# A change to a kernel

A Trainium2 kernel in Tile. Each change is traced through the code before it is run; then its result is given, and at the end why.

## The reference

~~~python
import jax, jax.numpy as jnp
from jax import lax
import numpy as np
D_MODEL = 1024
BATCH = 1
SEQ = 1024
DEPTH = 2
HEAD_DIM = 64
GRID_W = 64
D_FOURIER = D_MODEL // 4
D_LRU = 3 * D_MODEL // 8
D_NA = D_MODEL - D_FOURIER - D_LRU
D_MIX = D_FOURIER + D_LRU + D_NA
N_FOURIER_GROUPS = D_FOURIER // HEAD_DIM
N_LRU_HEADS = D_LRU // HEAD_DIM
N_NA_HEADS = D_NA // HEAD_DIM
D_IN = D_FOURIER + 2 * D_LRU + 3 * D_NA
CONV_W = 4
CONV_PAD_LEFT = 2
CONV_PAD_RIGHT = CONV_W - 1 - CONV_PAD_LEFT
LRU_C = 8.0
NA_KH = 8
NA_KW = 16
D_FF = -(-(8 * D_MODEL) // (3 * 256)) * 256
N_MOD = 6
EPS = 1e-6
kernel_name = "hybrid_fnet_rglru_natten_encoder"
def rms_norm(x, g):
    xf = x.astype(jnp.float32)
    y = xf * lax.rsqrt(jnp.mean(xf * xf, axis=-1, keepdims=True) + EPS)
    return (y * g.astype(jnp.float32)).astype(x.dtype)
def modulate(h, shift, scale):
    return h * (1 + scale[:, None, :]) + shift[:, None, :]
def fourier_mix(u, w_map):
    B, S, _ = u.shape
    ug = u.astype(jnp.float32).reshape(B, S, N_FOURIER_GROUPS, HEAD_DIM)
    f = jnp.real(jnp.fft.fft2(ug, axes=(1, 3), norm="ortho")).astype(u.dtype)
    y = jnp.einsum('bsgd,gde->bsge', f, w_map)
    return y.reshape(B, S, D_FOURIER)
def centred_depthwise_conv(u, w, b):
    S = u.shape[1]
    up = jnp.pad(u, ((0, 0), (CONV_PAD_LEFT, CONV_PAD_RIGHT), (0, 0)))
    y = sum(w[k] * up[:, k:k + S, :] for k in range(CONV_W))
    return y + b
def _linear_recurrence_combine(left, right):
    a_l, b_l = left
    a_r, b_r = right
    return a_l * a_r, a_r * b_l + b_r
def rg_lru_direction(u, w_a, b_a, w_x, b_x, lam, reverse):
    B, S, _ = u.shape
    uh = u.reshape(B, S, N_LRU_HEADS, HEAD_DIM)
    ra = jnp.einsum('bshd,hde->bshe', uh, w_a).reshape(B, S, D_LRU) + b_a
    rx = jnp.einsum('bshd,hde->bshe', uh, w_x).reshape(B, S, D_LRU) + b_x
    r = jax.nn.sigmoid(ra.astype(jnp.float32))
    i = jax.nn.sigmoid(rx.astype(jnp.float32))
    log_a = -LRU_C * r * jax.nn.softplus(-lam.astype(jnp.float32))
    a = jnp.exp(log_a)
    bterm = jnp.sqrt(-jnp.expm1(2.0 * log_a)) * (i * u.astype(jnp.float32))
    _, h = lax.associative_scan(_linear_recurrence_combine, (a, bterm), axis=1, reverse=reverse)
    return h
def neighbourhood_attention(q, k, v, rpb):
    B, S, H, dh = q.shape
    rows = S // GRID_W
    kh = min(NA_KH, rows)
    kw = NA_KW
    qg = q.reshape(B, rows, GRID_W, H, dh) * (HEAD_DIM ** -0.5)
    kg = k.reshape(B, rows, GRID_W, H, dh)
    vg = v.reshape(B, rows, GRID_W, H, dh)
    row_start = jnp.clip(jnp.arange(rows) - kh // 2, 0, rows - kh)
    cols = jnp.arange(GRID_W)
    col_start = jnp.clip(cols - kw // 2, 0, GRID_W - kw)
    col_idx = col_start[:, None] + jnp.arange(kw)[None, :]
    dc = col_idx - cols[:, None] + (NA_KW - 1)
    bias_c = rpb[:, :, dc]
    def one_row(r):
        rs = row_start[r]
        k_band = lax.dynamic_slice_in_dim(kg, rs, kh, axis=1)
        v_band = lax.dynamic_slice_in_dim(vg, rs, kh, axis=1)
        k_win = k_band[:, :, col_idx]
        v_win = v_band[:, :, col_idx]
        q_row = lax.dynamic_index_in_dim(qg, r, axis=1, keepdims=False)
        s = jnp.einsum('bqhd,brqkhd->bhqrk', q_row, k_win)
        dr = rs + jnp.arange(kh) - r + (NA_KH - 1)
        bias = jnp.transpose(bias_c[:, dr], (0, 2, 1, 3))
        s = s.astype(jnp.float32) + bias.astype(jnp.float32)
        p = jax.nn.softmax(s.reshape(B, H, GRID_W, kh * kw), axis=-1)
        p = p.reshape(B, H, GRID_W, kh, kw).astype(v.dtype)
        return jnp.einsum('bhqrk,brqkhd->bqhd', p, v_win)
    out = lax.map(one_row, jnp.arange(rows, dtype=jnp.int32))
    return jnp.transpose(out, (1, 0, 2, 3, 4)).reshape(B, S, H * dh)
def setup_inputs(seed: int = 0) -> dict:
    key = jax.random.key(seed)
    ks = jax.random.split(key, 24)
    f32 = jnp.float32
    def nrm(k, shape, scale):
        return jax.random.normal(k, shape, f32) * scale
    u = jax.random.uniform(ks[12], (DEPTH, 2, D_LRU), f32, minval=0.9, maxval=0.999)
    s = u ** (1.0 / LRU_C)
    lam = jnp.log(s) - jnp.log1p(-s)
    return {
        "x": nrm(ks[0], (BATCH, SEQ, D_MODEL), 1.0),
        "c": nrm(ks[1], (BATCH, D_MODEL), 1.0),
        "w_ada": nrm(ks[2], (DEPTH, D_MODEL, N_MOD * D_MODEL), 0.5 * D_MODEL ** -0.5),
        "b_ada": nrm(ks[3], (DEPTH, N_MOD * D_MODEL), 0.02),
        "g_mix": 1.0 + nrm(ks[4], (DEPTH, D_MODEL), 0.02),
        "g_ffn": 1.0 + nrm(ks[5], (DEPTH, D_MODEL), 0.02),
        "w_in": nrm(ks[6], (DEPTH, D_MODEL, D_IN), D_MODEL ** -0.5),
        "w_fourier": nrm(ks[7], (DEPTH, N_FOURIER_GROUPS, HEAD_DIM, HEAD_DIM), HEAD_DIM ** -0.5),
        "conv_w": nrm(ks[8], (DEPTH, CONV_W, D_LRU), 0.5),
        "conv_b": nrm(ks[9], (DEPTH, D_LRU), 0.02),
        "lru_w_a": nrm(ks[10], (DEPTH, 2, N_LRU_HEADS, HEAD_DIM, HEAD_DIM), HEAD_DIM ** -0.5),
        "lru_b_a": nrm(ks[11], (DEPTH, 2, D_LRU), 0.02),
        "lru_w_x": nrm(ks[13], (DEPTH, 2, N_LRU_HEADS, HEAD_DIM, HEAD_DIM), HEAD_DIM ** -0.5),
        "lru_b_x": nrm(ks[14], (DEPTH, 2, D_LRU), 0.02),
        "lru_lambda": lam,
        "na_rpb": nrm(ks[15], (DEPTH, N_NA_HEADS, 2 * NA_KH - 1, 2 * NA_KW - 1), 0.1),
        "w_out": nrm(ks[16], (DEPTH, D_MIX, D_MODEL), D_MIX ** -0.5),
        "w_ffn_gate": nrm(ks[17], (DEPTH, D_MODEL, D_FF), D_MODEL ** -0.5),
        "w_ffn_up": nrm(ks[18], (DEPTH, D_MODEL, D_FF), D_MODEL ** -0.5),
        "w_ffn_down": nrm(ks[19], (DEPTH, D_FF, D_MODEL), D_FF ** -0.5),
        "g_final": 1.0 + nrm(ks[20], (D_MODEL,), 0.02),
    }
def reference(x, c, w_ada, b_ada, g_mix, g_ffn, w_in, w_fourier, conv_w, conv_b,
              lru_w_a, lru_b_a, lru_w_x, lru_b_x, lru_lambda, na_rpb, w_out,
              w_ffn_gate, w_ffn_up, w_ffn_down, g_final):
    B, S, _ = x.shape
    c_act = jax.nn.silu(c)
    o1 = D_FOURIER
    o2 = o1 + D_LRU
    o3 = o2 + D_LRU
    o4 = o3 + D_NA
    o5 = o4 + D_NA
    for l in range(DEPTH):
        mod = c_act @ w_ada[l] + b_ada[l]
        sh1, sc1, gt1, sh2, sc2, gt2 = jnp.split(mod, N_MOD, axis=-1)
        h = modulate(rms_norm(x, g_mix[l]), sh1, sc1)
        p = h @ w_in[l]
        p_f, p_x, p_g = p[..., :o1], p[..., o1:o2], p[..., o2:o3]
        q = p[..., o3:o4].reshape(B, S, N_NA_HEADS, HEAD_DIM)
        k = p[..., o4:o5].reshape(B, S, N_NA_HEADS, HEAD_DIM)
        v = p[..., o5:].reshape(B, S, N_NA_HEADS, HEAD_DIM)
        y_f = fourier_mix(p_f, w_fourier[l])
        u = centred_depthwise_conv(p_x, conv_w[l], conv_b[l])
        h_fwd = rg_lru_direction(u, lru_w_a[l, 0], lru_b_a[l, 0], lru_w_x[l, 0],
                                 lru_b_x[l, 0], lru_lambda[l, 0], reverse=False)
        h_bwd = rg_lru_direction(u, lru_w_a[l, 1], lru_b_a[l, 1], lru_w_x[l, 1],
                                 lru_b_x[l, 1], lru_lambda[l, 1], reverse=True)
        y_l = jax.nn.gelu(p_g) * (h_fwd + h_bwd).astype(p_g.dtype)
        y_n = neighbourhood_attention(q, k, v, na_rpb[l])
        y = jnp.concatenate([y_f, y_l, y_n], axis=-1) @ w_out[l]
        x = x + gt1[:, None, :] * y
        h = modulate(rms_norm(x, g_ffn[l]), sh2, sc2)
        f = (jax.nn.silu(h @ w_ffn_gate[l]) * (h @ w_ffn_up[l])) @ w_ffn_down[l]
        x = x + gt2[:, None, :] * f
    return rms_norm(x, g_final)
_drawn_inputs = setup_inputs
def setup_inputs(seed=0):
    import zlib
    import numpy as np
    out = dict(_drawn_inputs(seed))
    spreads = {}
    factors = {'g_mix': 4.521,
     'g_ffn': 7.461,
     'lru_b_a': 8.0,
     'lru_b_x': 8.0,
     'na_rpb': 8.0,
     'g_final': 2.909}
    for name, (base, spread) in spreads.items():
        noise = np.random.default_rng([zlib.crc32(name.encode()), seed]).standard_normal(out[name].shape)
        drawn = base * np.exp(spread * noise) if base else spread * noise
        out[name] = __import__('jax').numpy.asarray(drawn.astype(out[name].dtype))
    for name, factor in factors.items():
        out[name] = (out[name] * factor).astype(out[name].dtype)
    return out
~~~

## The kernel

This version passes the check below. Parts that the changes do not touch are left out, as marked.

~~~python
import numpy as np
import concourse.bass as bass
import concourse.tile as tile
from concourse import mybir
F32 = mybir.dt.float32
F32R = mybir.dt.float32r
AF = mybir.ActivationFunctionType
ALU = mybir.AluOpType
P = 128
S = 1024
D = 1024
HALF = 512
DEPTH = 2
GW = 64
ROWS = 16
NFF = 22
FF_GROUPS = [(0, 8), (8, 15), (15, 22)]
NEG = -1.0e30
EPS = 1e-6
U = 1024
CONST = 900
T_F, T_X, T_G, T_Q, T_K = 0, 2, 5, 8, 11
V_GMIX, V_GFFN, V_CW, V_CB, V_BA, V_BX, V_LAM, V_ADA, V_N = 0, 8, 16, 28, 31, 37, 43, 49, 97
NS = ((0, 512), (512, 512))
FILL = (0, 1, 0, 1, 1, 1, 1)
TAIL = ((0, 512), (512, 256), (768, 256))
class Ring:
    def __init__(self, items):
        self.items = list(items)
        self.i = 0
    def __call__(self):
        r = self.items[self.i % len(self.items)]
        self.i += 1
        return r
def key_pairs(rp):
    if rp < 2:
        return 0, 4
    if rp > 5:
        return 4, 4
    return rp - 2, 5
class Trunk:
    def __init__(self, tc, sb, ps, dr, I, out):
        self.tc, self.nc, self.I, self.out = tc, tc.nc, I, out
        self.FA = sb.tile([P, 15 * U + CONST], F32, name="plain")
        self.RA = sb.tile([P, 20 * U], F32R, name="rounded")
        self.PS = ps.tile([P, 8, 512], F32, name="psum")
        self.xs = dr.tile([8, P, S], F32, name="xspill")
# ... lines 48 to 58 left out
    def f(self, off, n, p0=0, p1=P):
        return self.FA[p0:p1, off:off + n]
    def const(self, n):
        o = self.cptr
        self.cptr += n
        assert self.cptr <= 15 * U + CONST
        return o
    def bank(self, b, n=512, p0=0, p1=P):
        return self.PS[p0:p1, b, :n]
    def x(self, k, n):
        c0, w = n
        return self.f(self.X0 + k * U + c0, w)
    def y(self, j, c0=0, n=S, p0=0, p1=P):
        return self.f(self.X0 + j * U + c0, n, p0, p1)
    def h(self, k, n, lo):
        o = (8 * lo + k) * U + n[0]
        return self.RA[:, o:o + n[1]]
    def mm(self, out, lhsT, rhs, start, stop):
        self.nc.tensor.matmul(out=out, lhsT=lhsT, rhs=rhs, start=start, stop=stop)
    def mm3(self, out, lh, ll, rh, rl, start, stop):
        self.mm(out, lh, rh, start, False)
        self.mm(out, lh, rl, False, False)
        self.mm(out, ll, rh, False, stop)
    def act(self, out, in_, func, **kw):
        self.nc.scalar.activation(out=out, in_=in_, func=func, **kw)
    def tt(self, out, a, b, op):
        self.nc.vector.tensor_tensor(out=out, in0=a, in1=b, op=op)
    def stt(self, out, a, s, b, op0, op1):
        self.nc.vector.scalar_tensor_tensor(out=out, in0=a, scalar=s, in1=b, op0=op0, op1=op1)
    def ts(self, out, a, s1, op0, s2=None, op1=None):
        kw = {} if op1 is None else dict(op1=op1)
        self.nc.vector.tensor_scalar(out=out, in0=a, scalar1=s1, scalar2=s2, op0=op0, **kw)
    def split(self, src, hi, lo):
        self.act(hi, src, AF.Copy)
        self.tt(lo, src, hi.bitcast(F32), ALU.subtract)
    def w_load(self, src, n):
        def go():
            raw, o = self.f(self.WR(), n), self.WH()
            hi, lo = self.RA[:, o:o + n], self.RA[:, o + U:o + U + n]
            self.nc.sync.dma_start(out=raw, in_=src)
            self.split(raw, hi, lo)
            return hi, lo
        return go
    def fetch(self):
        self.nxt = next(self.stream, None)
        if self.nxt is not None:
            self.nxtw = self.nxt[0]()
    def pull(self):
        fn, w = self.nxt[1], self.nxtw
        self.fetch()
        self.bg(self.bgn)
        yield from fn(w)
    def run(self, njobs):
        for _ in range(njobs):
            for _ in self.pull():
                pass
    def run_with(self, njobs, side, every):
        i = 0
        for _ in range(njobs):
            for _ in self.pull():
                i += 1
                if i % every == 0:
                    next(side, None)
    def pieces(self, njobs):
        for _ in range(njobs):
            yield from self.pull()
    def setup(self):
        nc = self.nc
        self.vec = self.const(2 * V_N + 8)
        self.ident = self.const(P)
        self.ones = self.const(P)
        self.mod = [self.const(48) for _ in range(DEPTH)]
        self.coef = [self.const(16) for _ in range(DEPTH)]
        self.lam8 = [self.const(12) for _ in range(DEPTH)]
        self.tiny = self.const(36)
        self.st = Ring(self.const(4) for _ in range(12))
        nc.scalar.dma_start(out=self.f(self.T0 + 3 * U, U, 0, 1), in_=self.I["c"])
        nc.scalar.dma_start(out=self.f(self.vec, 2 * V_N + 8), in_=self.I["vecs"])
        nc.scalar.dma_start(out=self.f(self.ident, P), in_=self.I["ident"])
        nc.vector.memset(self.f(self.ones, P), 1.0)
        self.epsc = self.const(1)
        self.dg3 = self.const(P)
        nc.vector.memset(self.f(self.epsc, 1), EPS)
        row = self.f(self.T0 + 3 * U, U, 0, 1)
        self.act(row, row, AF.Silu)
        for i in range(2):
            self.mm(self.bank(i), self.f(self.ones, P, 0, 1), row[:, i * HALF:(i + 1) * HALF], True, True)
    def spread_c(self):
        self.nc.vector.tensor_copy(out=self.f(self.M0, U).rearrange("p (a b) -> p a b", a=2), in_=self.PS[:, 0:2, :])
    def v(self, l, j, n=1):
        return self.f(self.vec + l * V_N + j, n)
    def softplus(self, l):
        lam = self.v(l, V_LAM, 6)
        t = [self.f(self.tiny + 6 * i, 6) for i in range(6)]
        o = self.lam8[l]
        self.ts(t[0], lam, -1.0, ALU.mult)
        self.tt(t[1], lam, t[0], ALU.max)
        self.act(t[2], t[1], AF.Exp, scale=-1.0)
        self.ts(t[3], t[2], 2.0, ALU.add)
        self.nc.vector.reciprocal(out=t[3], in_=t[3])
        self.tt(t[2], t[2], t[3], ALU.mult)
        self.tt(t[3], t[2], t[2], ALU.mult)
        self.ts(t[4], t[3], 1.0 / 19, ALU.mult, 1.0 / 17, ALU.add)
        for q in (15, 13, 11, 9, 7, 5, 3, 1):
            self.tt(t[4], t[4], t[3], ALU.mult)
            self.ts(t[4], t[4], 1.0 / q, ALU.add)
        self.tt(t[4], t[4], t[2], ALU.mult)
        self.ts(t[0], t[0], 0.0, ALU.max)
        self.stt(t[4], t[4], 2.0, t[0], ALU.mult, ALU.add)
        self.ts(self.f(o, 6), t[4], 8.0, ALU.mult)
        self.ts(self.f(o + 6, 6), t[4], -8.0, ALU.mult)
    def mod_coef(self, l, which):
        sc = self.f(self.mod[l] + (8 if which == 0 else 32), 8)
        g = self.v(l, V_GMIX if which == 0 else V_GFFN, 8)
        self.stt(self.f(self.coef[l] + 8 * which, 8), sc, 1.0, g, ALU.add, ALU.mult)
    def matvec(self, raw, l, col):
        self.nc.vector.tensor_tensor_reduce(out=raw, in0=raw, in1=self.f(self.M0, U), op0=ALU.mult, op1=ALU.add,
                                            scale=1.0, scalar=0.0, accum_out=self.f(self.mod[l] + col, 1))
    def mod_steps(self, seq):
        raw = self.f(self.M0 + U, U)
        todo = [(l, c, j) for l, c in seq for j in range(8 * c, 8 * c + 8)]
        for i, (l, c, j) in enumerate(todo):
            self.nc.sync.dma_start(out=raw, in_=self.I["ada"][l, j])
            yield
            self.matvec(raw, l, j)
            if j % 8 == 7:
                m = self.f(self.mod[l] + 8 * c, 8)
                self.tt(m, m, self.v(l, V_ADA + 8 * c, 8), ALU.add)
    def bg(self, n):
        for _ in range(n):
            if self.steps is not None and next(self.steps, 0) == 0:
                self.steps = None
    def bg_all(self):
        while self.steps is not None:
            self.bg(1)
    def sumsq(self, n, k, acc, s, eng):
        if k == 0:
            self.act(acc, self.x(k, n), AF.Square)
        else:
            self.act(s, self.x(k, n), AF.Square)
            eng.tensor_tensor(out=acc, in0=acc, in1=s, op=ALU.add)
    def rstd(self, n, acc, ss, bank):
        for k in range(8):
            self.sumsq(n, k, acc, ss[k % 2], self.nc.vector)
        yield
        self.rstd_end(n, acc, bank)
    def rstd_end(self, n, acc, bank):
        b = self.bank(bank, n[1])
        self.mm(b, self.f(self.ones, P), acc, True, True)
        self.act(acc, b, AF.Sqrt, scale=1.0 / D, bias=self.f(self.epsc, 1))
        self.nc.vector.reciprocal(out=acc, in_=acc)
    def h_tile(self, l, which, n, k, t, rs):
        self.tt(t, self.x(k, n), rs, ALU.mult)
        self.h_act(l, which, n, k, t)()
    def h_act(self, l, which, n, k, t):
        hi, lo = self.h(k, n, 0), self.h(k, n, 1)
        kw = dict(scale=self.f(self.coef[l] + 8 * which + k, 1), bias=self.f(self.mod[l] + 24 * which + k, 1))
        self.act(hi, t, AF.Identity, **kw)
        self.act(t, t, AF.Identity, **kw)
        return lambda: self.tt(lo, t, hi.bitcast(F32), ALU.subtract)
    def norm(self, l, which, n, bank):
        acc = self.f(self.T0 + n[0], HALF)
        ts = [self.f(self.T0 + HALF * i, HALF) for i in (2, 3)]
        yield from self.rstd(n, acc, ts, bank)
        for k in range(8):
            self.h_tile(l, which, n, k, ts[k % 2], acc)
        yield
    def proj(self, w, n, bank, evac):
        b = self.bank(bank)
        for k in range(8):
            c = slice(k * P, k * P + P)
            self.mm3(b, w[0][:, c], w[1][:, c], self.h(k, n, 0), self.h(k, n, 1), k == 0, k == 7)
            if k == 7:
                evac(b)
            yield
    def jobs(self):
        for l in range(DEPTH):
            yield from self.mix_jobs(l)
            yield from self.ffn_jobs(l)
    def w_in_job(self, l, t, ns, banks, evac):
        def fn(w):
            for n in ns:
                yield from self.proj(w, n, banks(), lambda b, n=n: evac(t, n, b))
        return self.w_load(self.I["w_in"][l, t], U), fn
    def mix_jobs(self, l):
        job = lambda t, ns: self.w_in_job(l, t, ns, self.ps_mm, self.evac_tile)
        if l:
            for n in NS:
                for t in (T_X, T_X + 1, T_X + 2, T_G):
                    yield job(t, (n,))
            for t in (T_G + 1, T_G + 2):
                yield job(t, NS)
        for t in (T_F, T_F + 1)[l == 0:]:
            yield job(t, NS)
        yield from self.v_jobs(l)
        qk = lambda t, s, bk: self.w_in_job(l, t, NS, bk, self.qk_evac(s))
        yield qk(T_Q, 0.125, self.ps_mm)
        yield from self.dft_jobs(l)
        yield qk(T_K, 1.0, self.ps_mm)
        for pr in (1, 2):
            yield qk(T_Q + pr, 0.125, Ring([0]))
            yield qk(T_K + pr, 1.0, Ring([0]))
        yield from self.w_out_jobs(l)
    def evac_tile(self, t, n, b):
        j = t if t < T_X else (t + 3 if t < T_G else t - 3)
        self.act(self.y(j, *n), b, AF.Copy)
    def start(self):
        nc, l = self.nc, 0
        A, B = NS
        xq = iter([(n, k) for n in NS for k in range(8)])
        def load_x(cnt):
            for _ in range(cnt):
                n, k = next(xq)
                nc.sync.dma_start(out=self.x(k, n), in_=self.I["xT"][k, :, n[0]:n[0] + n[1]])
        tiles = (T_X, T_X + 1, T_X + 2, T_G, T_G + 1, T_G + 2, T_F)
        NT = len(tiles)
        NW = NT * P
        with self.tc.tile_pool(name="start", bufs=1) as pool:
            WT = pool.tile([P, 12 * NW], F32R, name="startw")
            AT = pool.tile([P, 5 * U + HALF], F32, name="starta")
            raws = Ring([AT[:, i * U:(i + 1) * U] for i in range(5)] + [self.f(self.M0 + U, U)])
            sq = AT[:, 5 * U:5 * U + HALF]
            wts = []
            acc, accb = [self.f(self.T0 + HALF * i, HALF) for i in range(2)]
            ts = [self.f(self.T0 + HALF * i, HALF) for i in (2, 3)]
            tb = [AT[:, i * HALF:(i + 1) * HALF] for i in range(4)]
            b1 = self.f(self.tiny, 8)
            def fetch(k):
                raw = self.f(self.WR(), NW)
                nc.sync.dma_start(out=raw, in_=self.I["w_in0"][k])
                rs = [raws() for _ in range(2)]
                for i in range(2):
                    nc.sync.dma_start(out=rs[i], in_=self.I["ada"][0, 8 * (1 - i) + k])
                return rs, raw
            def split_w(k):
                if k < 2:
                    o = self.WH.items[k]
                    hi, lo = self.RA[:, o:o + NW], self.RA[:, o + NW:o + 2 * NW]
                else:
                    o = (k - 2) * 2 * NW
                    hi, lo = WT[:, o:o + NW], WT[:, o + NW:o + 2 * NW]
                wts.append((hi, lo))
                self.split(got[k][1], hi, lo)
            def coef(k):
                rs = got[k][0]
                self.matvec(rs[0], 0, 8 + k)
                self.matvec(rs[1], 0, k)
                self.stt(self.f(self.coef[0] + k, 1), self.f(self.mod[0] + 8 + k, 1), b1[:, k:k + 1],
                         self.v(0, V_GMIX + k, 1), ALU.add, ALU.mult)
                m = self.f(self.mod[0] + k, 1)
                self.tt(m, m, self.v(0, V_ADA + k, 1), ALU.add)
            def mult(n, k, t, rs, eng):
                eng.tensor_tensor(out=t, in0=self.x(k, n), in1=rs, op=ALU.mult)
            def prods(n, k, i, b):
                hi, lo = wts[k]
                c = slice(i * P, i * P + P)
                self.mm3(self.bank(b), hi[:, c], lo[:, c], self.h(k, n, 0), self.h(k, n, 1), k == 0, k == 7)
                if k == 7:
                    self.evac_tile(tiles[i], n, self.bank(b))
            with self.tc.manual_schedule(engines={mybir.EngineType.DVE, mybir.EngineType.Activation,
                                                  mybir.EngineType.Pool}):
                load_x(8)
                got = [fetch(0), fetch(1)]
                load_x(4)
                got.append(fetch(2))
                load_x(4)
                for q in range(8):
                    self.sumsq(A, q, acc, ts[q % 2], nc.vector)
                    if q == 3:
                        self.spread_c()
                self.ts(b1, self.v(0, V_ADA + 8, 8), 1.0, ALU.add)
                split_w(0)
                coef(0)
                self.rstd_end(A, acc, 7)
                mult(A, 0, ts[0], acc, nc.vector)
                for k in range(10):
                    if k < 7:
                        mult(A, k + 1, ts[(k + 1) % 2], acc, nc.gpsimd)
                    if k < 8:
                        lo = self.h_act(0, 0, A, k, ts[k % 2])
                        if k < 7:
                            split_w(k + 1)
                        lo()
                        if k < 5:
                            got.append(fetch(k + 3))
                        if k < 7:
                            coef(k + 1)
                    if 2 <= k < 6:
                        for q in (2 * k - 4, 2 * k - 3):
                            self.sumsq(B, q, accb, sq, nc.gpsimd)
                    if k == 9:
                        for q in range(3):
                            mult(B, q, tb[q % 4], accb, nc.gpsimd)
                            self.h_act(0, 0, B, q, tb[q % 4])()
                    if k >= 2:
                        for i in range(NT):
                            prods(A, k - 2, i, i)
                    if k == 7:
                        self.rstd_end(B, accb, 7)
                for q in range(3, 8):
                    mult(B, q, tb[q % 4], accb, nc.gpsimd)
                    self.h_act(0, 0, B, q, tb[q % 4])()
            self.steps = self.mod_steps([(0, 2), (0, 4), (0, 3)])
            for k in range(8):
                for i in range(2):
                    prods(B, k, i, (7, 0)[i])
            self.softplus(0)
            self.softplus(1)
            for i in range(2, NT - 2):
                for k in range(8):
                    prods(B, k, i, i - 1)
            for k in range(8):
                if k == 2:
                    self.fetch()
                for i in range(NT - 2, NT):
                    prods(B, k, i, i - 1)
    def lru_conv(self, l, j):
        px = self.y(5 + j)
        u = self.f(self.T0 + (j % 2) * U, S)
        cw = lambda k: self.v(l, V_CW + k * 3 + j, 1)
        self.act(u, px, AF.Identity, scale=cw(2), bias=self.v(l, V_CB + j, 1))
        for k, s in ((0, -2), (1, -1), (3, 1)):
            a, b = max(0, -s), S - max(0, s)
            self.stt(u[:, a:b], px[:, a + s:b + s], cw(k), u[:, a:b], ALU.mult, ALU.add)
        return u
    def lru(self, l, RT, FT):
        nc = self.nc
        R = lambda i, c0, n: RT[:, i * U + c0:i * U + c0 + n]
        F = lambda i: FT[:, i * U:(i + 1) * U]
        banks = Ring([2, 4])
        for j in range(3):
            u = self.lru_conv(l, j)
            raw = self.f(self.WR(), HALF)
            nc.sync.dma_start(out=raw, in_=self.I["lru_w"][l, j])
            self.split(raw, R(2, 0, HALF), R(2, HALF, HALF))
            self.split(u, R(0, 0, S), R(1, 0, S))
            yield
            for d in range(2):
                for q in range(2):
                    b0 = banks()
                    w = (2 * d + q) * P
                    for n in NS:
                        self.mm3(self.bank(b0 + n[0] // HALF), R(2, w, P), R(2, HALF + w, P),
                                 R(0, *n), R(1, *n), True, True)
                    self.act(F(2 * d + q).rearrange("p (a b) -> p a b", a=2), self.PS[:, b0:b0 + 2, :], AF.Sigmoid,
                             bias=self.v(l, (V_BX if q else V_BA) + 3 * d + j, 1))
                    if d == 0 or q == 0:
                        yield
            for d in range(2):
                nc.gpsimd.tensor_tensor(out=F(2 * d + 1), in0=F(2 * d + 1), in1=u, op=ALU.mult)
            for d in range(2):
                self.act(F(4 + d), F(2 * d), AF.Tanh, scale=self.f(self.lam8[l] + 3 * d + j, 1))
            for d in range(2):
                self.act(F(2 * d), F(2 * d), AF.Exp, scale=self.f(self.lam8[l] + 6 + 3 * d + j, 1))
            sq = F(6)
            for d in range(2):
                self.act(sq, F(2 * d), AF.Square)
                self.stt(F(4 + d), sq, 1.0, F(4 + d), ALU.add, ALU.mult)
            for d in range(2):
                self.act(F(4 + d), F(4 + d), AF.Sqrt)
            for d in range(2):
                a, i, t = F(2 * d), F(2 * d + 1), F(4 + d)
                self.tt(i, i, t, ALU.mult)
                if d:
                    a, i, t = a[:, ::-1], i[:, ::-1], t[:, ::-1]
                nc.vector.tensor_tensor_scan(out=t, data0=a, data1=i, initial=0.0, op0=ALU.mult, op1=ALU.add)
            self.tt(self.y(5 + j), F(4), F(5), ALU.add)
    def lru_end(self):
        for j in range(3):
            self.act(self.y(2 + j), self.y(2 + j), AF.Gelu_apprx_tanh)
            self.tt(self.y(2 + j), self.y(2 + j), self.y(5 + j), ALU.mult)
    def v_jobs(self, l):
        banks = [6, 7, 0, 1]
        for n in NS:
            for kp in range(4):
                def fn(w, n=n, kp=kp):
                    for kk in range(2):
                        k = 2 * kp + kk
                        o = slice(kk * 384, kk * 384 + 384)
                        for c in range(4):
                            cc = slice(c * P, c * P + P)
                            self.mm3(self.bank(banks[c], 384), self.h(k, n, 0)[:, cc], self.h(k, n, 1)[:, cc],
                                     w[0][:, o], w[1][:, o], k == 0, k == 7)
                            if k == 7:
                                v0 = (4 * (n[0] // HALF) + c) * 768
                                self.split(self.bank(banks[c], 384), self.V[:, v0:v0 + 384],
                                           self.V[:, v0 + 384:v0 + 768])
                            yield
                yield self.w_load(self.I["wv"][l, kp], 768), fn
    def fourier_z(self, l, ZT, CT, pool):
        nc = self.nc
        self.ZT = ZT
        self.CT = CT
        alt = CT[0:1, 0:HALF]
        cs = self.X0 + 7 * U
        nc.scalar.dma_start(out=self.f(cs, 2 * P), in_=self.I["chan"])
        nc.gpsimd.dma_start(out=alt, in_=self.I["alt"])
        self.fst = [self.st() for _ in range(2)]
        bds = []
        for t in range(2):
# ... lines 459 to 461 left out
            bd = cs + 256 * (1 + t)
            bds.append(bd)
            nc.vector.memset(self.f(bd, 2 * P), 0.0)
            ue, uo = self.f(self.T0 + t * U, HALF), self.f(self.T0 + t * U + HALF, HALF)
            nc.vector.tensor_copy(out=ue[:, 0:1], in_=u[:, 0:1])
            nc.vector.memset(uo[:, 0:1], 0.0)
            rev = u[:, S - 1:HALF:-1]
            self.tt(ue[:, 1:], u[:, 1:HALF], rev, ALU.add)
            self.tt(uo[:, 1:], u[:, 1:HALF], rev, ALU.subtract)
            st = self.fst[t]
            for i in range(2):
                nc.vector.tensor_reduce(out=self.f(st + i, 1), in_=u[:, i::2], axis=mybir.AxisListType.X,
                                        op=ALU.add)
            self.tt(self.f(st, 1), self.f(st, 1), self.f(st + 1, 1), ALU.subtract)
        yield
        for t in range(2):
# ... lines 478 to 480 left out
            for i in range(2):
                for e in range(2):
                    p0, p1 = 64 * e, 64 * e + 64
                    nc.vector.tensor_copy(out=self.f(bd + i * P + 64 * e, 64, p0, p1),
                                          in_=self.PS[p0:p1, 2 + t, i * 64:i * 64 + 64])
        yield
        for t in range(2):
# ... lines 488 to 500 left out
            self.split(self.PS[0:1, b, 0:P], CT[0:1, z5:z5 + P], CT[0:1, z5 + P:z5 + 2 * P])
            nc.vector.tensor_copy(out=self.f(st + 1, 1), in_=self.PS[:, b, P:P + 1])
            yield
    def dft_jobs(self, l):
        banks = [[4, 5], [6, 7]]
        for c in range(4):
            def fn(w, c=c):
                for t in range(2):
# ... lines 509 to 514 left out
                    if c == 3:
                        A, B = [self.bank(x) for x in banks[t]]
# ... lines 517 to 523 left out
                        self.tt(y[:, S - 1:HALF:-1], A[:, 1:], tmp[:, 1:], ALU.add)
                        self.nc.vector.tensor_copy(out=y[:, HALF:HALF + 1], in_=self.f(self.fst[t] + 1, 1))
            yield self.w_load(self.I["dft"][c], U), fn
    def qk_evac(self, scale):
        st = {}
        def evac(t, n, b):
            if n[0] == 0:
                self.qk[t] = st[t] = self.QK()
            o = st[t] + n[0]
            hi, lo = self.QT[:, o:o + n[1]], self.QT[:, o + U:o + U + n[1]]
            self.act(hi, b, AF.Copy, scale=scale)
            self.stt(lo, b, scale, hi.bitcast(F32), ALU.mult, ALU.subtract)
        return evac
    def attention_setup(self, RT, FT):
        self.RT = RT
        self.PT = Ring(U * i for i in range(2))
        self.BI = Ring([self.T0, self.T0 + 1536])
        o = self.T0 + 3072
        self.pfree = [(FT[:, i * 640:(i + 1) * 640], self.f(o + 640 + i * P, P)) for i in range(3)]
        self.pfree.append((self.f(o, 640), self.f(self.dg3, P)))
        self.SB = Ring([2, 4])
        self.TB = Ring([6, 7])
        self.bias = {}
    def bias_load(self, l, head):
        if head < 6 and head not in self.bias:
            self.bias[head] = self.BI()
            self.nc.scalar.dma_start(out=self.f(self.bias[head], 1536), in_=self.I["bias"][l, head])
# ... lines 551 to 564 left out
    def softmax(self, head, rp, sps):
# ... lines 566 to 574 left out
        a = 1 if nk == 4 else 2
        nc.vector.tensor_tensor_reduce(
            out=pt.rearrange("p (a b) -> p a b", a=a), in0=sps,
            in1=self.f(bo, n).rearrange("p (a b) -> p a b", a=a),
            op0=ALU.add, op1=ALU.max, scale=1.0, scalar=-3.0e38, accum_out=sc(0))
        self.ts(sc(1), sc(0), -1.0, ALU.mult)
        self.act(pt, pt, AF.Exp, bias=sc(1), accum_out=sc(2))
        nc.vector.reciprocal(out=sc(3), in_=sc(2))
        self.ts(dg, self.f(self.ident, P), sc(3), ALU.mult)
        return kp0, nk, pt, dg, slot
    def transposes(self, units, kp):
        tb = self.TB()
        us = [i for i, u in enumerate(units) if u[0] <= kp < u[0] + u[1]]
        a, b = us[0] * P, (us[-1] + 1) * P
        for i in us:
            k0, nk, pt, dg, _ = units[i]
            self.mm(self.PS[:, tb, i * P:i * P + P], pt[:, (kp - k0) * P:(kp - k0 + 1) * P], dg, True, True)
        po = self.PT()
        ph, pl = self.RT[:, po:po + b - a], self.RT[:, po + HALF:po + HALF + b - a]
        self.split(self.PS[:, tb, a:b], ph, pl)
        return a, b, ph, pl
    def attention(self, l, fill):
# ... lines 597 to 599 left out
        for gi, (head, grp) in enumerate(groups):
# ... lines 601 to 617 left out
            for idx, kp in enumerate(order):
                a, b, ph, pl = tr
                for i in range(4):
                    if last[i] == idx:
                        self.pfree.append(units[i][4])
                if idx + 1 < 6:
                    tr = self.transposes(units, order[idx + 1])
                    for i in range(4):
                        if last[i] == idx + 1:
                            self.pfree.append(units[i][4])
                            last[i] = -1
                if not hold:
# ... lines 630 to 632 left out
                    while rps and len(pend) < 2:
                        rp = rps.pop(0)
                        pend.append((rp, self.scores(nxt[0], rp)))
                    while pend and self.pfree:
                        rp, sps = pend.pop(0)
# ... lines 638 to 644 left out
            while nxt and (rps or pend):
                if hold:
                    fill(gi, 7)
                while rps and len(pend) < 2:
                    rp = rps.pop(0)
                    pend.append((rp, self.scores(nxt[0], rp)))
                rp, sps = pend.pop(0)
                nu[rp] = self.softmax(nxt[0], rp, sps)
            units = [nu[rp] for rp in sorted(nu)]
    def mix(self, l, nb):
# ... lines 655 to 657 left out
        with tc.tile_pool(name=f"v{l}", bufs=1) as vp:
            self.V = vp.tile([P, 6 * U], F32R, name=f"v{l}")
            with tc.tile_pool(name=f"lru{l}", bufs=1) as pool:
                RT = pool.tile([P, 3 * U], F32R, name=f"lr{l}")
                FT = pool.tile([P, 7 * U], F32, name=f"lf{l}")
# ... lines 663 to 680 left out
            with tc.tile_pool(name=f"qk{l}", bufs=1) as qp:
                self.QT = qp.tile([P, 6 * U], F32R, name=f"qk{l}")
                self.QK = Ring(2 * U * i for i in range(3))
                self.qk = {}
                with tc.tile_pool(name=f"fo{l}", bufs=1) as pool:
                    fz = self.fourier_z(l, pool.tile([P, 4 * U], F32R, name=f"fz{l}"), self.QT[:, 4 * U:5 * U], pool)
# ... lines 687 to 697 left out
                with tc.tile_pool(name=f"at{l}", bufs=1) as pool:
                    self.attention_setup(pool.tile([P, 2 * U], F32R, name=f"ar{l}"),
                                         pool.tile([P, 2 * U], F32, name=f"af{l}"))
# ... lines 701 to 706 left out
        def take(g, n):
            for _ in range(n):
                if next(g, 0) == 0:
                    pass
        def drain(g):
            for _ in g:
                pass
# ... lines 714 to 737 left out
    def y_split(self, j):
        self.split(self.y(j), self.RA[:, j * U:(j + 1) * U], self.RA[:, (8 + j) * U:(9 + j) * U])
    def x_load(self, l, m):
        src = self.I["xT"] if l == 0 else self.xs
        self.nc.gpsimd.dma_start(out=self.f(self.X0 + m * U, U), in_=src[m])
    def add_x(self, l, m, n, b, mod):
        self.stt(self.x(m, n), b, self.f(self.mod[l] + mod + m, 1), self.x(m, n), ALU.mult, ALU.add)
    def w_out_part(self, l, m, n, k0, k1, banks):
        def fn(w):
            b = self.bank(banks())
            for k in range(k0, k1):
                c = slice((k - k0) * P, (k - k0 + 1) * P)
                self.mm3(b, w[0][:, c], w[1][:, c], self.h(k, n, 0), self.h(k, n, 1), k == k0, k == k1 - 1)
                if k == k1 - 1:
                    self.add_x(l, m, n, b, 16)
                yield
        return self.w_load(self.I["w_out"][l, m, :, k0 * P:k1 * P], (k1 - k0) * P), fn
    def w_out_jobs(self, l):
        A, B = NS
# ... lines 757 to 761 left out
        def fn(w):
            for m, n in [(m, A) for m in range(7)] + [(0, B), (1, B)]:
                b = self.bank(self.ps_all())
                c = slice(m * P, m * P + P)
                self.mm3(b, w[0][:, c], w[1][:, c], self.h(7, n, 0), self.h(7, n, 1), True, True)
                self.add_x(l, m, n, b, 16)
                yield
# ... lines 769 to 771 left out
    def w_out(self, l):
        A, B = NS
        self.ps_all.i = 2
        self.y_split(7)
        self.x_load(l, 7)
        self.run(4)
        na = self.norm(l, 1, A, self.ps_all())
        next(na)
        self.run(1)
        for _ in na:
            pass
        self.run(5)
        nb = self.norm(l, 1, B, self.ps_all())
        next(nb)
        return nb
    def ff_jobs(self, l, f_, i, ns):
        gs = {}
        def gate(w):
            for n in ns:
                def ev(b, n=n):
                    gs[n] = b
                yield from self.proj(w, n, self.ps_all(), ev)
        def up(w):
            for n in ns:
                def ev(b, n=n):
                    t = self.f(self.TR(), HALF)
                    self.act(t, gs[n], AF.Silu)
                    self.tt(t, b, t, ALU.mult)
                    o = 2 * i * U + n[0]
                    self.split(t, self.A[:, o:o + HALF], self.A[:, o + U:o + U + HALF])
                yield from self.proj(w, n, self.ps_all(), ev)
        yield self.w_load(self.I["wg"][l, f_], U), gate
        yield self.w_load(self.I["wu"][l, f_], U), up
    def down_job(self, l, lo_, hi_, m, ns, spill):
        nk = hi_ - lo_
        def fn(w):
            for n in ns:
                b = self.bank(self.ps_all(), n[1])
                for i in range(nk):
                    o = 2 * i * U + n[0]
                    c = slice(i * P, i * P + P)
                    self.mm3(b, w[0][:, c], w[1][:, c], self.A[:, o:o + n[1]], self.A[:, o + U:o + U + n[1]],
                             i == 0, i == nk - 1)
                    if i == nk - 1:
                        self.add_x(l, m, n, b, 40)
                        if spill:
                            self.nc.gpsimd.dma_start(out=self.xs[m, :, n[0]:n[0] + n[1]], in_=self.x(m, n))
                    yield
        return self.w_load(self.I["wd"][l, m, :, lo_ * P:hi_ * P], nk * P), fn
    def ffn_jobs(self, l):
        for gi, (lo_, hi_) in enumerate(FF_GROUPS):
            fs = list(range(lo_, hi_))
            if gi == 0:
                for n in NS:
                    for f_ in fs[:3]:
                        yield from self.ff_jobs(l, f_, f_ - lo_, (n,))
                fs = fs[3:]
            for f_ in fs:
                yield from self.ff_jobs(l, f_, f_ - lo_, NS)
            last = gi == len(FF_GROUPS) - 1
            parts = [NS] if not last else ([(n,) for n in NS] if l + 1 < DEPTH else [(n,) for n in TAIL])
            for ns in parts:
                for m in range(8):
                    yield self.down_job(l, lo_, hi_, m, ns, last and l + 1 < DEPTH)
    def ffn(self, l, nb):
        self.TR.i = 0
        self.run(1)
        for _ in nb:
            pass
        if l == 0:
            cb = self.f(self.M0, U)
            self.nc.sync.dma_start(out=cb, in_=self.I["c"].broadcast_to((P, U)))
            self.act(cb, cb, AF.Silu)
            self.steps = self.mod_steps([(0, 5)] + [(1, c) for c in (1, 0, 2, 4, 3, 5)])
            self.bgn = 1
        self.run(11)
        n = FF_GROUPS[0][1] * 2 - 6 + 8
        for lo_, hi_ in FF_GROUPS[1:]:
            n += 2 * (hi_ - lo_) + 8
        self.run(n - 8)
        if l == 0:
            self.bg_all()
            self.bgn = 0
            self.mod_coef(1, 0)
            self.mod_coef(1, 1)
        if l + 1 < DEPTH:
            self.run(8)
            na = self.norm(l + 1, 0, NS[0], self.ps_all())
            next(na)
            self.run(1)
            for _ in na:
                pass
            self.run(7)
            nb = self.norm(l + 1, 0, NS[1], self.ps_all())
            next(nb)
            return nb
        self.run(8)
        for i in range(len(TAIL)):
            fin = self.final(TAIL[i], i)
            next(fin)
            if i + 1 < len(TAIL):
                self.run(1)
            for _ in fin:
                pass
            if i + 1 < len(TAIL):
                self.run(7)
    def final(self, n, i):
        w = n[1]
        acc = self.f(self.T0 + n[0], w)
        ss = [self.f(self.T0 + U + (2 * i + j) * 256 if w == 256 else self.T0 + U + j * HALF, w) for j in range(2)]
        yield from self.rstd(n, acc, ss, self.ps_all())
        for k in range(8):
            self.stt(self.x(k, n), self.x(k, n), self.f(self.vec + 2 * V_N + k, 1), acc, ALU.mult, ALU.mult)
            (self.nc.sync if i == len(TAIL) - 1 else self.nc.gpsimd).dma_start(
                out=self.out[k, :, n[0]:n[0] + w], in_=self.x(k, n))
        yield
    def main(self):
        self.setup()
        self.stream = self.jobs()
        nb = None
        for l in range(DEPTH):
            self.mix(l, nb)
            nb = self.w_out(l)
            with self.tc.tile_pool(name=f"ff{l}", bufs=1) as pool:
                self.A = pool.tile([P, 16 * U], F32R, name=f"a{l}")
                nb = self.ffn(l, nb)
def hybrid_trunk_kernel(tc, I, out):
    with tc.tile_pool(name="sb", bufs=1) as sb, \
            tc.tile_pool(name="ps", bufs=1, space=bass.MemoryType.PSUM) as ps, \
            tc.tile_pool(name="dr", bufs=1, space=bass.MemoryType.DRAM) as dr:
        with tc.manual_schedule(engines={mybir.EngineType.PE}):
            Trunk(tc, sb, ps, dr, I, out).main()
def _constants():
    n = np.arange(512)
    ang = 2.0 * np.pi * ((n[:, None] * n[None, :]) % 1024) / 1024.0
    dft = np.concatenate([np.cos(ang), np.sin(ang)], 1).astype(np.float32).reshape(4, 128, 1024)
    d = np.arange(64)
    a6 = 2.0 * np.pi * ((d[:, None] * d[None, :]) % 64) / 64.0
    chan = np.zeros((128, 256), np.float32)
    for i, t in enumerate((np.cos(a6), np.sin(a6))):
        for e in range(2):
            chan[64 * e:64 * e + 64, 128 * i + 64 * e:128 * i + 64 * e + 64] = t / 256.0
    alt = np.where(np.arange(512) % 2 == 0, 1.0, -1.0).astype(np.float32)[None]
    return dict(dft=dft, chan=chan, alt=alt, ident=np.eye(128, dtype=np.float32))
def _bias_index():
    p = np.arange(2)[:, None, None, None]
    c = np.arange(64)[None, :, None, None]
    kc = np.arange(64)[None, None, None, :]
    start = np.clip(c - 8, 0, 48)
    incol = (kc >= start) & (kc < start + 16)
    out = []
    for os_, interior in ((np.arange(-6, 8), False), (np.arange(-4, 6), True)):
        dr = os_[None, None, :, None] - p
        ok = incol & (dr >= -7) & (dr <= 7)
        if interior:
            ok = ok & (dr >= -4) & (dr <= 3)
        idx = (dr + 7) * 31 + (kc - c + 15)
        out.append(np.where(ok, idx, 465).reshape(128, -1))
    return np.concatenate(out, 1)
def _tiles(w, nt):
    w = w.reshape(w.shape[0], 8, 128, nt, 128)
    return w.transpose(0, 3, 2, 1, 4).reshape(w.shape[0], nt, 128, 1024)
def _layout(i):
    a = {k: np.asarray(v) for k, v in i.items()}
    L = DEPTH
    w_in = a["w_in"]
    cols = np.concatenate([w_in[..., :1792]], -1)
    colv = lambda x, n: x.reshape(-1, n, 128).transpose(2, 0, 1).reshape(128, -1)
    vecs = []
    for l in range(L):
        vecs += [colv(a["g_mix"][l], 8), colv(a["g_ffn"][l], 8), colv(a["conv_w"][l], 3), colv(a["conv_b"][l], 3),
                 colv(a["lru_b_a"][l], 3), colv(a["lru_b_x"][l], 3), colv(a["lru_lambda"][l], 3),
                 colv(a["b_ada"][l], 48)]
    vecs.append(colv(a["g_final"], 8))
    lru = np.zeros((L, 3, 128, 4, 128), np.float32)
    for q, nm in enumerate(("lru_w_a", "lru_w_x")):
        for d in range(2):
            for h in range(6):
                e = 64 * (h % 2)
                lru[:, h // 2, e:e + 64, 2 * d + q, e:e + 64] = a[nm][:, d, h]
    rpb = np.concatenate([a["na_rpb"].reshape(L, 6, 465), np.full((L, 6, 1), NEG, np.float32)], -1)
    wd = a["w_ffn_down"].reshape(L, NFF, 128, 8, 128).transpose(0, 3, 2, 1, 4).reshape(L, 8, 128, NFF * 128)
    r = dict(
        xT=a["x"][0].T.reshape(8, 128, S),
        c=a["c"],
        ada=a["w_ada"].transpose(0, 2, 1).reshape(L, 48, 128, 1024),
        vecs=np.concatenate(vecs, 1),
        w_in=_tiles(cols, 14),
        w_in0=np.concatenate([w_in[0, :, 256:1024], w_in[0, :, :128]], -1).reshape(8, 128, 896),
        wv=w_in[..., 1792:].reshape(L, 4, 2, 128, 384).transpose(0, 1, 3, 2, 4).reshape(L, 4, 128, 768),
        lru_w=lru.reshape(L, 3, 128, 512),
        wf=a["w_fourier"].reshape(L, 2, 128, 64),
        bias=rpb[:, :, _bias_index()],
        w_out=_tiles(a["w_out"], 8),
        w_out7=a["w_out"][:, 896:],
        wg=_tiles(a["w_ffn_gate"], NFF),
        wu=_tiles(a["w_ffn_up"], NFF),
        wd=wd,
    )
    r.update(_constants())
    return r
def kernel(**inputs):
    import concourse.bacc as _bacc
    from concourse.bass_utils import run_bass_kernel_spmd as _run
    nc = _bacc.Bacc("TRN2", target_bir_lowering=False, num_devices=1)
    arrays, I = {}, {}
    for name, a in _layout(inputs).items():
        a = np.ascontiguousarray(a)
        arrays[f"in_{name}"] = a
        I[name] = nc.dram_tensor(f"in_{name}", a.shape, mybir.dt.from_np(a.dtype), kind="ExternalInput").ap()
    out = nc.dram_tensor("out_0", (8, 128, S), F32, kind="ExternalOutput").ap()
    with tile.TileContext(nc) as tc:
        hybrid_trunk_kernel(tc, I, out)
    r = _run(nc, [arrays], core_ids=[0])
    return np.ascontiguousarray(r.results[0]["out_0"].reshape(D, S).T)[None]
~~~

## The check

Each version is built for the chip and then run in the instruction-level simulator with its race detector on. The run must end, and the outputs must be finite and agree with the reference within bounds. A version can fail by a data race, a semaphore race, a deadlock, NaN or inf, wrong values, a read of memory that it has not written, or a refusal by the build. The simulator fills memory that was never written with NaN and refuses most reads of bytes that still belong to an earlier tile. Tile gives a tile its slot at its first write; tiles of one tag take their slots in the order in which the code first writes them, while other ready work may be reordered; a deadlock over slots is found when the kernel is built. The race detector takes semaphore waits and drains, with what follows from them, as order. Queue order serves between TensorE's matmuls and transposes, except in the row-tile case below; on another engine it does not order a compute instruction's write after an earlier compute instruction's read, whatever the distance. It also counts as data races, when nothing orders them, two engines on one PSUM bank and 32-partition quadrant, reads included; two matmuls from different row tiles of one tiling mode into one bank and quadrant; and two Pool instructions in which different Q7 cores both read or both write the same 16 partitions, the cores being counted from each operand's start partition. A wait on an engine's compute instruction covers its earlier compute instructions. Most reads of SBUF or PSUM bytes last written under another tensor's name are refused, padding included.

## Change 1, to the kernel above

~~~diff
--- before.py
+++ after.py
@@ -300,9 +300,7 @@
                 wts.append((hi, lo))
                 self.split(got[k][1], hi, lo)
             def coef(k):
-                rs = got[k][0]
-                self.matvec(rs[0], 0, 8 + k)
-                self.matvec(rs[1], 0, k)
+                self.matvec(got[k][0][1], 0, k)
                 self.stt(self.f(self.coef[0] + k, 1), self.f(self.mod[0] + 8 + k, 1), b1[:, k:k + 1],
                          self.v(0, V_GMIX + k, 1), ALU.add, ALU.mult)
                 m = self.f(self.mod[0] + k, 1)
@@ -323,11 +321,12 @@
                 got.append(fetch(2))
                 load_x(4)
                 for q in range(8):
-                    self.sumsq(A, q, acc, ts[q % 2], nc.vector)
+                    self.sumsq(A, q, acc, self.x(4 + q % 4, B), nc.vector)
                     if q == 3:
                         self.spread_c()
                 self.ts(b1, self.v(0, V_ADA + 8, 8), 1.0, ALU.add)
                 split_w(0)
+                self.matvec(got[0][0][0], 0, 8)
                 coef(0)
                 self.rstd_end(A, acc, 7)
                 mult(A, 0, ts[0], acc, nc.vector)
@@ -335,9 +334,11 @@
                     if k < 7:
                         mult(A, k + 1, ts[(k + 1) % 2], acc, nc.gpsimd)
                     if k < 8:
+                        if k < 7:
+                            split_w(k + 1)
                         lo = self.h_act(0, 0, A, k, ts[k % 2])
                         if k < 7:
-                            split_w(k + 1)
+                            self.matvec(got[k + 1][0][0], 0, 9 + k)
                         lo()
                         if k < 5:
                             got.append(fetch(k + 3))
~~~

### Trace

1. The diff, hunk by hunk.
 - Hunk 1: `coef(k)` loses `self.matvec(rs[0], 0, 8 + k)` and keeps the one for column `k`.
 - Hunk 2: the A-half `sumsq` scratch moves from `ts[q % 2]` (T0 area) to `self.x(4 + q % 4, B)`, which is plain SBUF at `X0 + (4 + q % 4) * U + 512`, 512 wide. A matvec for column 8 is added before `coef(0)`.
 - Hunk 3: `split_w(k + 1)` moves in front of `h_act`, and `matvec(got[k + 1][0][0], 0, 9 + k)` takes its old place between `h_act` and `lo()`.

2. Does every scale column still get computed before `coef` reads it? `coef(k)` reads `self.mod[0] + 8 + k`. For k=0, column 8 is written just before `coef(0)`. In trip k=0 column 9 is written before `coef(1)`; in trip k=3 column 12 before `coef(4)`; in trip k=6 column 15 before `coef(7)`. All eight columns 8..15 are written once, on the same VectorE order as their reader, and Tile tracks these tiles. The columns agree.

3. Is the weight row alive at the moved matvec? `raws` has six slots and each `fetch` takes two, so `fetch(k + 3)` reuses the slots of `got[k]`. In trip k=0, `fetch(3)` reuses the slots of `got[0]`, whose matvecs ran before the loop. In trip k=4, `fetch(7)` reuses those of `got[4]`, read in trip 3. The moved matvec in trip k reads `got[k + 1]`; `got[1]` and `got[2]` exist before the loop, and trip 6 reads `got[7]`, appended in trip 4. `self.M0` is filled by `spread_c` at q == 3, earlier than column 8's matvec. No stale row and no index error.

4. Does moving `split_w` disturb `h_act` or close a cycle of waits? `split_w(k + 1)` needs only `got[k + 1][1]`, fetched two trips or more earlier, or before the loop. `h_act` needs `t` from the Pool multiply and the coefficients from `coef(k)` of the previous trip. Neither depends on something placed later: `fetch(k + 3)` still follows `split_w(k + 1)`, and `lo()` still follows both activations. On VectorE the new sequence is the weight subtract, the matvec, the `lo` subtract, `coef`. Each has its inputs issued earlier, so no cycle appears.

5. Are the new scratch operands legal? `act(s, self.x(k, n), AF.Square)` writes fp32 SBUF over 128 partitions and 512 columns, and VectorE `tensor_tensor` reads `acc` and `s`, both starting at partition 0. Shapes and engines fit, and the offset stays within the X area.

6. What do those bytes hold at that moment? `xq` runs `(n, k) for n in NS for k in range(8)`. `load_x(8)` takes x(0..7, A); the next `load_x(4)` takes x(0..3, B); the last `load_x(4)`, just before the loop, takes x(4..7, B). So all of B is loaded in program order before the first `sumsq`.
 Running the loop: q=0 writes `acc` only. q=1 squares x(1, A) into x(5, B); q=2 into x(6, B); q=3 into x(7, B); q=4 into x(4, B); q=5, 6, 7 overwrite 5, 6, 7 again. Tile orders each ScalarE write after the DMA into the same bytes, so the DMA's data lands first and is then replaced. There is no race, just a definite overwrite.

7. Does anything reload x(4..7, B) before it is read? `xq` is exhausted after sixteen loads. In trips k=4 and k=5, `self.sumsq(B, q, accb, sq, nc.gpsimd)` handles q=4..7 and squares the squares. Then `mult(B, q, ...)` for q=4..7 multiplies the same clobbered tiles and `h_act(0, 0, B, ...)` writes them into h. `x_load` restores x from `I["xT"]`, but only later, after the projections consumed h.

8. How large is the effect? For tokens 512..1023 of layer 0, half of the 1024 channels hold squares of other tokens' channels, and the norm is wrong as well. Every projection of that half takes h as input, scaled by g_mix of about 4.5. The values are squares of normal numbers, hence finite; `Sqrt` gets a positive mean, so NaN does not follow.

9. Weighing: the moved matvec and split close cleanly. The overwritten x(4..7, B) happens on every ordering, fully synchronised and on written memory, so no race or uninitialised read precedes it. The forecast is a run that ends with finite outputs disagreeing widely with the reference.

Verdict before the run: it gives wrong values (chance of passing: 3 in 100).

### Result

The version gave wrong values.

~~~text
output 0 (1, 1024, 1024): relative error 1.124e+00 (under 2e-2 is asked for); farthest at (0, 451, 358): 10.054142951965332 for -19.21625328063965
~~~

## Trying a fix

Steps 6 and 7 found this fault: the scratch `self.x(4 + q % 4, B)` destroys live input, hence relative error 1.124e+00 against 2e-2. The farthest element (0, 451, 358) is in half A, which the sequence-wide Fourier mix also reaches.

~~~diff
--- before.py
+++ after.py
@@ -322,5 +322,5 @@
                 load_x(4)
                 for q in range(8):
-                    self.sumsq(A, q, acc, self.x(4 + q % 4, B), nc.vector)
+                    self.sumsq(A, q, acc, ts[q % 2], nc.vector)
                     if q == 3:
                         self.spread_c()
~~~

The squares of half A return to `ts[0]` and `ts[1]`, which hold nothing live until `mult(A, 0, ts[0], acc, nc.vector)`, so x(4..7, B) keeps its loaded data. No space is added. The remaining risk lies in the kept reordering of `split_w` and the scale matvecs, whose operands are all loaded, and read before `fetch(k + 3)` reuses a slot. A pass is very likely. Chance of passing: 96 in 100.

The patched version passed the check.

The run confirms that x(4..7, B) survives and that the kept moves of `split_w` and the scale matvecs pass with it; the patched version was not run on a chip. The patch cures the fault and gives up the scratch move, one part of the change. The code shows another place to mend: `sq`, unused until trip k = 2, though a single buffer would make the squares take turns. No run tested the kept moves each alone.

## Why change 1 failed

Tile keeps the written order of accesses to the same bytes: the load lands first, then the squares replace it. That comes from the code plus Tile's tracking of write order, and it protects no value that is still to be read. Before the change `ts[q % 2]` in the T0 area held the squares, so the x tiles survived. The same ordered instructions would give a chip the same wrong values; not run there.

The trace in hindsight. The forecast was right. Step 6 decided it, by placing the load of x(4..7, B) before the loop and running the overwrites; step 7 then found the later readers. Recounted, `sumsq(B, ...)` reaches q = 4, 5 at k = 4 and q = 6, 7 at k = 5, and six `raws` slots taken two at a time do make `fetch(k + 3)` reuse the slots of `got[k]`. Step 7's remark on `x_load` touches calls in left-out lines, though the readers in `start` decide the matter without them. The result fits the closed doubts on the moved matvec and split, since the patched version keeps both. Step 4 is inexact for trip k = 0: there `t` comes from `mult(A, 0, ts[0], acc, nc.vector)` on VectorE, not from Pool, and `coef(0)` runs before the loop; both still precede `h_act`, so its conclusion stands.

To carry over. When a change borrows part of a data buffer as scratch, list the loads already issued into those bytes and the reads still to come before the bytes are filled anew; ordering by Tile makes an overwrite definite, it does not preserve the data.
